# A change to a kernel

A Trainium2 kernel in Tile for eight cores. Each change is traced through the code before it is run; then its result is given, and at the end why.

## The reference

~~~python
import math
import jax, jax.numpy as jnp
from jax import lax
import numpy as np
D_MODEL = 1024
BATCH = 1
SEQ = 1024
DEPTH = 1
CHUNK = 64
Q_BLOCK = 128
MIX_WIDTH = D_MODEL
HG_WIDTH = MIX_WIDTH // 2
HG_HEADS = 4
HG_DK = HG_WIDTH // HG_HEADS
FOX_WIDTH = MIX_WIDTH - HG_WIDTH
FOX_HEADS = 8
FOX_DH = FOX_WIDTH // FOX_HEADS
IN_COLS = 4 * HG_WIDTH + 3 * FOX_WIDTH + FOX_HEADS
N_EXPERT_GROUPS = 4
EXPERTS_PER_GROUP = 4
N_EXPERTS = N_EXPERT_GROUPS * EXPERTS_PER_GROUP
TOP_K = 2
EXPERT_HIDDEN = D_MODEL // 2
NORM_EPS = 1e-6
NEG_INF = -1e30
kernel_name = "hybrid_hgrn2_fox_hiermoe_block"
def rms_norm(x, gain):
    xf = x.astype(jnp.float32)
    y = xf * lax.rsqrt(jnp.mean(xf * xf, axis=-1, keepdims=True) + NORM_EPS)
    return (y * gain.astype(jnp.float32)).astype(x.dtype)
def hgrn2_mixer(q_raw, f_raw, i_raw, g_raw, lower_bound, norm_gain):
    B, S, _ = q_raw.shape
    nc = S // CHUNK
    f32 = jnp.float32
    q = jax.nn.silu(q_raw.astype(f32))
    lb = lower_bound.astype(f32)
    f = lb + (1.0 - lb) * jax.nn.sigmoid(f_raw.astype(f32))
    log_f = jnp.log(f)
    k = 1.0 - f
    v = i_raw.astype(f32)
    def to_chunks(t):
        return t.reshape(B, nc, CHUNK, HG_HEADS, HG_DK).transpose(1, 0, 3, 2, 4)
    causal = jnp.tril(jnp.ones((CHUNK, CHUNK), dtype=bool))
    def step(state, inp):
        qc, kc, vc, lfc = inp
        b = jnp.cumsum(lfc, axis=2)
        o_inter = jnp.einsum('bhtk,bhkv->bhtv', qc * jnp.exp(b), state)
        diff = b[:, :, :, None, :] - b[:, :, None, :, :]
        decay = jnp.where(causal[:, :, None], jnp.exp(jnp.minimum(diff, 0.0)), 0.0)
        scores = jnp.einsum('bhtk,bhtsk,bhsk->bhts', qc, decay, kc)
        o_intra = jnp.einsum('bhts,bhsv->bhtv', scores, vc)
        b_last = b[:, :, -1:, :]
        new_state = (jnp.exp(b_last[:, :, 0, :])[..., None] * state
                     + jnp.einsum('bhsk,bhsv->bhkv', kc * jnp.exp(b_last - b), vc))
        return new_state, o_inter + o_intra
    s0 = jnp.zeros((B, HG_HEADS, HG_DK, HG_DK), f32)
    _, o = lax.scan(step, s0, (to_chunks(q), to_chunks(k), to_chunks(v), to_chunks(log_f)))
    o = o.transpose(1, 0, 3, 2, 4).reshape(B, S, HG_HEADS, HG_DK)
    o = rms_norm(o, norm_gain)
    o = o.reshape(B, S, HG_WIDTH) * jax.nn.silu(g_raw.astype(f32))
    return o.astype(q_raw.dtype)
def fox_mixer(q_raw, k_raw, v_raw, f_raw, f_bias, norm_gain):
    B, S, _ = q_raw.shape
    f32 = jnp.float32
    def heads(t):
        return t.astype(f32).reshape(B, S, FOX_HEADS, FOX_DH).transpose(0, 2, 1, 3)
    q = heads(q_raw) * (FOX_DH ** -0.5)
    k = heads(k_raw)
    v = heads(v_raw)
    log_f = jax.nn.log_sigmoid(f_raw.astype(f32) + f_bias.astype(f32))
    cum = jnp.cumsum(log_f, axis=1).transpose(0, 2, 1)
    key_pos = jnp.arange(S)
    def block(i):
        start = i * Q_BLOCK
        qb = lax.dynamic_slice_in_dim(q, start, Q_BLOCK, axis=2)
        cb = lax.dynamic_slice_in_dim(cum, start, Q_BLOCK, axis=2)
        logits = jnp.einsum('bhtd,bhsd->bhts', qb, k) + (cb[..., :, None] - cum[..., None, :])
        mask = (start + jnp.arange(Q_BLOCK))[:, None] >= key_pos[None, :]
        logits = jnp.where(mask, logits, NEG_INF)
        p = jax.nn.softmax(logits, axis=-1)
        return jnp.einsum('bhts,bhsd->bhtd', p, v)
    o = lax.map(block, jnp.arange(S // Q_BLOCK))
    o = o.transpose(1, 0, 3, 2, 4).reshape(B, S, FOX_HEADS, FOX_DH)
    o = rms_norm(o, norm_gain)
    return o.reshape(B, S, FOX_WIDTH).astype(q_raw.dtype)
def hier_moe(x, w_group, b_group, w_expert, b_expert, w_gate, w_up, w_down):
    B, S, D = x.shape
    t = x.reshape(-1, D)
    pg = jax.nn.softmax((t @ w_group + b_group).astype(jnp.float32), axis=-1)
    gsel = jnp.argmax(pg, axis=-1)
    pg_sel = jnp.max(pg, axis=-1)
    e_logits = (t @ w_expert + b_expert).astype(jnp.float32).reshape(-1, N_EXPERT_GROUPS, EXPERTS_PER_GROUP)
    e_logits = jnp.take_along_axis(e_logits, gsel[:, None, None], axis=1)[:, 0]
    pe = jax.nn.softmax(e_logits, axis=-1)
    top_p, top_i = lax.top_k(pe, TOP_K)
    top_p = top_p / jnp.sum(top_p, axis=-1, keepdims=True)
    expert_id = gsel[:, None] * EXPERTS_PER_GROUP + top_i
    weights = pg_sel[:, None] * top_p
    gates = jnp.sum(jax.nn.one_hot(expert_id, N_EXPERTS, dtype=jnp.float32) * weights[..., None], axis=1)
    gates = gates.astype(t.dtype)
    y = jnp.zeros_like(t)
    for e in range(N_EXPERTS):
        h = jax.nn.silu(t @ w_gate[e]) * (t @ w_up[e])
        y = y + gates[:, e:e + 1] * (h @ w_down[e])
    return y.reshape(B, S, D)
def setup_float32(seed: int = 0) -> dict:
    key = jax.random.key(0)
    ks = jax.random.split(key, 20)
    f32 = jnp.float32
    L, D = DEPTH, D_MODEL
    nrm = lambda k, shape, scale: jax.random.normal(k, shape, f32) * scale
    return {
        "x": jax.random.normal(ks[0], (BATCH, SEQ, D), f32),
        "attn_norm": 1.0 + nrm(ks[1], (L, D), 0.02),
        "w_in": nrm(ks[2], (L, D, IN_COLS), D ** -0.5),
        "hg_lb_logits": nrm(ks[3], (L + 1, HG_WIDTH), 0.5),
        "hg_norm": 1.0 + nrm(ks[4], (L, HG_DK), 0.02),
        "fox_f_bias": nrm(ks[5], (L, FOX_HEADS), 0.1),
        "fox_norm": 1.0 + nrm(ks[6], (L, FOX_DH), 0.02),
        "w_out": nrm(ks[7], (L, MIX_WIDTH, D), MIX_WIDTH ** -0.5),
        "ffn_norm": 1.0 + nrm(ks[8], (L, D), 0.02),
        "w_group": nrm(ks[9], (L, D, N_EXPERT_GROUPS), D ** -0.5),
        "b_group": nrm(ks[10], (L, N_EXPERT_GROUPS), 0.01),
        "w_expert": nrm(ks[11], (L, D, N_EXPERTS), D ** -0.5),
        "b_expert": nrm(ks[12], (L, N_EXPERTS), 0.01),
        "w_gate": nrm(ks[13], (L, N_EXPERTS, D, EXPERT_HIDDEN), D ** -0.5),
        "w_up": nrm(ks[14], (L, N_EXPERTS, D, EXPERT_HIDDEN), D ** -0.5),
        "w_down": nrm(ks[15], (L, N_EXPERTS, EXPERT_HIDDEN, D), EXPERT_HIDDEN ** -0.5),
        "final_norm": 1.0 + nrm(ks[16], (D,), 0.02),
    }
def reference_float32(x, attn_norm, w_in, hg_lb_logits, hg_norm, fox_f_bias, fox_norm, w_out, ffn_norm,
              w_group, b_group, w_expert, b_expert, w_gate, w_up, w_down, final_norm):
    lb_all = jnp.cumsum(jax.nn.softmax(hg_lb_logits.astype(jnp.float32), axis=0), axis=0)
    o0 = 0
    o1 = o0 + HG_WIDTH
    o2 = o1 + HG_WIDTH
    o3 = o2 + HG_WIDTH
    o4 = o3 + HG_WIDTH
    o5 = o4 + FOX_WIDTH
    o6 = o5 + FOX_WIDTH
    o7 = o6 + FOX_WIDTH
    h = x
    for l in range(DEPTH):
        xn = rms_norm(h, attn_norm[l])
        u = xn @ w_in[l]
        o_a = hgrn2_mixer(u[..., o0:o1], u[..., o1:o2], u[..., o2:o3], u[..., o3:o4],
                          lb_all[l], hg_norm[l])
        o_b = fox_mixer(u[..., o4:o5], u[..., o5:o6], u[..., o6:o7], u[..., o7:IN_COLS],
                        fox_f_bias[l], fox_norm[l])
        h = h + jnp.concatenate([o_a, o_b], axis=-1) @ w_out[l]
        h = h + hier_moe(rms_norm(h, ffn_norm[l]), w_group[l], b_group[l], w_expert[l], b_expert[l],
                         w_gate[l], w_up[l], w_down[l])
    return rms_norm(h, final_norm)
_drawn_inputs = setup_float32
def setup_float32(seed=0):
    import zlib
    import numpy as np
    out = dict(_drawn_inputs(seed))
    spreads = {}
    factors = {'hg_norm': 4.222,
     'fox_norm': 2.777,
     'ffn_norm': 2.704,
     'b_group': 4.358,
     'b_expert': 7.284,
     'final_norm': 2.861}
    for name, (base, spread) in spreads.items():
        noise = np.random.default_rng([zlib.crc32(name.encode()), seed]).standard_normal(out[name].shape)
        drawn = base * np.exp(spread * noise) if base else spread * noise
        out[name] = __import__('jax').numpy.asarray(drawn.astype(out[name].dtype))
    for name, factor in factors.items():
        out[name] = (out[name] * factor).astype(out[name].dtype)
    return out
def setup_inputs():
    return {k: jnp.asarray(v).astype(jnp.bfloat16) for k, v in setup_float32(0).items()}
def reference(**inputs):
    out = reference_float32(**{k: v.astype(jnp.float32) for k, v in inputs.items()})
    return jax.tree.map(lambda v: v.astype(jnp.bfloat16), out)
~~~

## The kernel

This version passes the check below. Parts that the changes do not touch are left out, as marked.

~~~python
import concourse.bass as bass
from concourse import mybir
from concourse.libnrt import CoreAddress
from concourse.replica_groups import get_dma_mask_from_physical, logical_to_physical_core_id
from concourse.kernels.custom_comms.mesh import tile_mesh_allgather_device, tile_mesh_alltoall_device
AX = ("core_a", "core_b", "hbm")
BF = mybir.dt.bfloat16
F16 = mybir.dt.float16
F32 = mybir.dt.float32
U32 = mybir.dt.uint32
I32 = mybir.dt.int32
U8 = mybir.dt.uint8
ACTF = mybir.ActivationFunctionType
ALU = mybir.AluOpType
AXL = mybir.AxisListType
EPS = 1e-6
CAP = 256
ECAP = 168
WIN = ((0, ECAP), (CAP - ECAP, CAP))
PCAP = 48
def input_shard_spec():
    return {
        "x": (None, AX, None),
    }
def kernel(tc, ins, outs):
    nc = tc.nc
    V, A, T, P_, S_ = nc.vector, nc.scalar, nc.tensor, nc.gpsimd, nc.sync
    G = [list(range(8))]
# ... lines 29 to 34 left out
    DI, DC, DR = mybir.DependencyInfo, mybir.DependencyClass, mybir.DependencyReason
    def after(inst, earlier, cls=DC.Sync):
        tc.add_manual_dep(inst.ins, earlier.ins.name, DI(cls, DR.DATA), reason="order")
    def queued(inst, earlier):
        after(inst, earlier, DC.NoSync)
    EXPLN = "natural_log_exp_and_others"
    pre0 = A.preload_act_table_set(EXPLN)
    perm_cm = tc.sbuf_pool(name="perm", bufs=1)
    perm = perm_cm.__enter__()
# ... lines 44 to 46 left out
    mix = mix_cm.__enter__()
    ET = mybir.EngineType
    sched = tc.manual_schedule(engines={ET.PE, ET.DVE, ET.Activation, ET.SP})
    sched.__enter__()
    def ps(shape=(128, 512), dt=F32):
        return psum.tile(list(shape), dt, name="ps", tag="A", bufs=8)
    def warm(rhs, n):
        pw = ps()
        for _ in range(n):
            T.matmul(pw[:, 0:rhs.shape[-1]], rhs[:, 0:128], rhs, start=True, stop=True)
    x_own = perm.tile([128, 1024], BF, name="x_own")
    S_.dma_start(out=x_own[:], in_=ins["x"][0])
    ag8 = mix.tile([128, 8], BF, name="ag8")
    lbl = perm.tile([128, 2], BF, name="lbl")
    whg = [mix.tile([128, 8, 128], BF, name="whg%d" % j) for j in range(2)]
    wvg = mix.tile([128, 8, 256], BF, name="wvg")
    wqk = mix.tile([128, 8, 128], BF, name="wqk")
    wvf = mix.tile([128, 8, 65], BF, name="wvf")
    fbias = perm.tile([128, 1], BF, name="fbias")
    ogain = perm.tile([128, 8], BF, name="ogain")
    fg8 = perm.tile([128, 8], BF, name="fg8")
    wo = perm.tile([128, 8, 1024], BF, name="wo")
    wr = perm.tile([128, 8, 24], BF, name="wr")
    rbias = perm.tile([128, 24], BF, name="rbias")
    ngain = perm.tile([128, 1024], BF, name="ngain")
    wg = perm.tile([128, 2, 8, 512], BF, name="wg")
    wu = perm.tile([128, 2, 8, 512], BF, name="wu")
    wd = perm.tile([128, 2, 4, 1024], BF, name="wd")
    def wcol(off, n):
        return w_in[:, ds(off, n)].rearrange("(a p) c -> p a c", p=128)
    with nc.allow_non_contiguous_dma(reason="per-channel vectors and column slices"):
        A.dma_start(out=ag8[:], in_=ins["attn_norm"][0].rearrange("(a p) -> p a", p=128))
        A.dma_start(out=lbl[:], in_=ins["hg_lb_logits"][:, ds(head * 128, 128)].rearrange("l p -> p l"))
# ... lines 80 to 96 left out
    NROW = 8 * PCAP + CAP
    PC = ((0, 512), (512, 256), (768, 256))
    yb = [nc.dram_tensor("yb%d" % n, (NROW, w), F16) for n, (c0, w) in enumerate(PC)]
    zrow = perm.tile([128, 512], F16, name="zrow")
    V.memset(zrow[:], 0.0)
    for n, (c0, w) in enumerate(PC):
# ... lines 103 to 106 left out
        with nc.allow_non_contiguous_dma(reason="per-channel vectors and column slices"):
# ... lines 108 to 130 left out
    ones_f = perm.tile([128, 512], F32, name="ones_f")
    P_.memset(ones_f[:], 1.0)
    eps_t = perm.tile([128, 1], F32, name="eps_t")
    P_.memset(eps_t[:], EPS)
    ident32 = perm.tile([128, 128], F32, name="ident32")
    P_.affine_select(out=ident32[:], in_=ones_f[:, 0:128], pattern=[[-1, 128]], compare_op=ALU.is_equal, fill=0.0,
                     base=0, channel_multiplier=1)
    ident = perm.tile([128, 128], F16, name="ident")
    V.tensor_copy(ident[:], ident32[:])
    warm(zrow[:], 8)
    xss = mix.tile([128, 2], F32, name="xss")
    xjk = mix.tile([128, 2, 512], F32, name="xjk", tag="t4")
    queued(A.activation(xjk[:, 0, :], x_own[:, 0:512], ACTF.Square, accum_out=xss[:, 0:1]), pre0)
    V.scalar_tensor_tensor(xjk[:, 1, :], x_own[:, 512:1024], 1.0, x_own[:, 512:1024], ALU.mult, ALU.mult, accum_out=xss[:, 1:2])
    xrs = mix.tile([128, 1], F32, name="xrs")
    xb = mix.tile([128, 1], F32, name="xb")
# ... lines 147 to 149 left out
    xn = mix.tile([128, 1024], F16, name="xn")
    xTs = [mix.tile([128, 4, 128], F16, name="xTs%d" % c) for c in range(2)]
    xTg = [mix.tile([128, 8, 4, 128], F16, name="xTg%d" % c) for c in range(2)]
    agf = mix.tile([128, 8], F32, name="agf")
    V.tensor_copy(agf[:], ag8[:])
    fbf = mix.tile([128, 1], F32, name="fbf")
# ... lines 156 to 163 left out
    with tc.collective(replica_groups=G, shared_outs=[xTg[0][:], xTg[1][:]], sems=2) as cc:
        incs = [cc.remote_dma_broadcast_einops(xTg[c][:], xTs[c][:], remote_sem=cc.sems[c], repeat="R p k f -> S p R k f")
                for c in range(2)]
        trig0 = cc.triggers[0]
        for c in range(2):
            cc.wait_inc(cc.sems[c], incs[c], acquire=[xTg[c][:]])
    later_loads(trig0)
    warm(zrow[:], 5)
    identb = perm.tile([128, 128], BF, name="identb")
    V.tensor_copy(identb[:], ident32[:])
    xTo = perm.tile([128, 8, 128], BF, name="xTo")
# ... lines 175 to 178 left out
    lb = perm.tile([128, 1], F32, name="lb")
    oml = perm.tile([128, 1], F32, name="oml")
    dl = perm.tile([128, 1], F32, name="dl")
    V.tensor_sub(dl[:], lbl[:, 1:2], lbl[:, 0:1])
    V.tensor_scalar(dl[:], dl[:], 85.0, None, ALU.min)
    el_ = perm.tile([128, 1], F32, name="el_")
# ... lines 185 to 189 left out
    zero32 = perm.tile([128, 128], F32, name="zero32")
    P_.memset(zero32[:], 0.0)
    mask_ts = perm.tile([128, 128], BF, name="mask_ts")
    P_.affine_select(out=mask_ts[:], in_=zero32[:], pattern=[[-1, 128]], compare_op=ALU.is_ge, fill=-1e30, base=0,
                     channel_multiplier=1)
    mask_st = perm.tile([128, 128], BF, name="mask_st")
    P_.affine_select(out=mask_st[:], in_=zero32[:], pattern=[[1, 128]], compare_op=ALU.is_ge, fill=-1e30, base=0,
                     channel_multiplier=-1)
    tri_incl = perm.tile([128, 128], F32, name="tri_incl")
    P_.affine_select(out=tri_incl[:], in_=ones_f[:, 0:128], pattern=[[1, 128]], compare_op=ALU.is_ge, fill=0.0, base=0,
                     channel_multiplier=-1)
    tri_strict = perm.tile([128, 128], F16, name="tri_strict")
    V.tensor_sub(tri_strict[:], tri_incl[:], ident32[:])
    ones16 = perm.tile([128, 128], F16, name="ones16")
    V.tensor_copy(ones16[:], ones_f[:, 0:128])
    Qa = mix.tile([128, 1024], F16, name="Qa")
    Ka = mix.tile([128, 1024], F16, name="Ka")
# ... lines 207 to 211 left out
    Va = mix.tile([128, 8, 65], F16, name="Va")
    P_.memset(Va[:, :, 64:65], 1.0)
    par = perm.tile([128, 8], F32, name="par")
    P_.iota(par[:], pattern=[[0, 4], [1, 2]], base=0, channel_multiplier=0, allow_small_or_imprecise_dtypes=True)
    def level_mask(nm, w):
        m = perm.tile([128, 128], F32, name="lm32_" + nm)
        cur = perm.tile([128, 128], F32, name="lmc_" + nm)
        B = 2 * w if nm != "base" else 8
# ... lines 220 to 231 left out
        m8 = perm.tile([128, 4, 128], U8, name="lm8_" + nm)
# ... lines 233 to 235 left out
    St = mix.tile([128, 4, 128], F16, name="St")
    P_.memset(St[:], 0.0)
    io4 = perm.tile([128, 16], F32, name="io4")
    P_.iota(io4[:], pattern=[[1, 16]], base=0, channel_multiplier=0, allow_small_or_imprecise_dtypes=True)
    meta = perm.tile([128, 8, 6], F16, name="meta")
    P_.iota(meta[:, :, 0], pattern=[[128, 8]], base=0, channel_multiplier=1, allow_small_or_imprecise_dtypes=True)
    P_.memset(meta[:, :, 1], 1.0)
    blk = perm.tile([128, 8], F32, name="blk")
    P_.iota(blk[:], pattern=[[PCAP, 8]], base=0, channel_multiplier=0, allow_small_or_imprecise_dtypes=True)
    seg = perm.tile([128, 24], F16, name="seg")
    base16 = perm.tile([128, 24], F16, name="base16")
    neg16 = perm.tile([128, 128], F16, name="neg16")
# ... lines 248 to 254 left out
    ioc = perm.tile([128, CAP], F16, name="ioc")
    P_.iota(ioc[:], pattern=[[1, CAP]], base=1, channel_multiplier=0, allow_small_or_imprecise_dtypes=True)
    cst = perm.tile([128, 3, 8, 16], F16, name="cst")
    P_.iota(cst[:], pattern=[[1, 3], [0, 8], [3, 16]], base=1, channel_multiplier=0, allow_small_or_imprecise_dtypes=True)
    trash = perm.tile([128, 2], F32, name="trash")
    P_.iota(trash[:], pattern=[[128, 2]], base=8 * PCAP, channel_multiplier=1, allow_small_or_imprecise_dtypes=True)
    lgt = perm.tile([128, 24], F32, name="lgt")
    P_.memset(rbias[:, 4:8], -3e38)
    P_.memset(wr[:, :, 4:8], 0.0)
    def xt(k, r0, n):
        return xTg[k // 4][:, r0:r0 + n, k % 4, :]
# ... lines 266 to 271 left out
    def proj_q(j, c):
        if c == 0:
            pq[j] = ps()
        xh = xTg[c][:, ds(half * 4, 4), :, :]
        for k in range(4):
            T.matmul(pq[j][:], whg[j][:, c * 4 + k, :], xh[:, :, k, :], start=(c == 0 and k == 0), stop=(c == 1 and k == 3))
    def proj_qk(cb, c):
        if c == 0:
            pqk[cb] = ps()
        for k in range(c * 4, c * 4 + 4):
            T.matmul(pqk[cb][:], wqk[:, k, :], xt(k, cb * 4, 4), start=(k == 0), stop=(k == 7))
    def proj_v(c):
        pv[c] = ps((128, 4, 65))
        for t in range(4):
            for k in range(8):
                T.matmul(pv[c][:, t, :], xTg[k // 4][:, c * 4 + t, k % 4, :], wvf[:, k, :], start=(k == 0), stop=(k == 7))
    def vg_mm(t):
        if t % 2 == 0:
            pvg[t // 2] = ps((128, 2, 256))
        for k in range(8):
            T.matmul(pvg[t // 2][:, t % 2, :], xTg[k // 4][:, ds(half * 4 + t, 1), k % 4, :].rearrange("p a f -> p (a f)"),
                     wvg[:, k, :], start=(k == 0), stop=(k == 7))
    V.tensor_copy(fbf[:], fbias[:])
    e2 = mix.tile([128, 2, 512], F32, name="e2", tag="t4")
    sg = mix.tile([128, 512], F32, name="sg")
    lf = mix.tile([128, 512], F32, name="lf")
    b = mix.tile([128, 512], F32, name="b")
    k16 = mix.tile([128, 512], F16, name="k16")
    q16 = mix.tile([128, 512], F16, name="q16")
    z = mix.tile([128, 8], F32, name="z")
    az = mix.tile([128, 8], F32, name="az")
    lg = mix.tile([128, 8], F32, name="lg")
    inc = mix.tile([128, 8], F32, name="inc")
    hl = mix.tile([128, 8, 2], F16, name="hl")
    ncum = mix.tile([128, 8], F32, name="ncum")
    vg = mix.tile([128, 4, 256], F16, name="vg")
    mx2 = mix.tile([128, 2, 8], F32, name="mx2")
    nm16 = mix.tile([128, 8], F16, name="nm16")
    PT = mix.tile([128, 36, 128], F16, name="PT")
    lsum = mix.tile([128, 8], F32, name="lsum")
    fss = mix.tile([128, 8], F32, name="fss")
    fsq = mix.tile([128, 8, 64], F32, name="fsq")
    osf = perm.tile([128, 8, 64], F16, name="osf")
    b4 = b[:].rearrange("p (a c) -> p a c", c=128)
    bst = mix.tile([128, 4], F32, name="bst")
    dd = mix.tile([128, 2, 4, 128], F32, name="dd")
    ee = mix.tile([128, 2, 512], F16, name="ee")
    kk = mix.tile([128, 512], F16, name="kk")
    qq = mix.tile([128, 512], F16, name="qq")
    dec = mix.tile([128, 4], F32, name="dec")
    dec0 = mix.tile([128, 4], F32, name="dec0")
    kt = mix.tile([128, 512], F16, name="kt")
    sl_ = mix.tile([128, 4, 128], F32, name="sl_")
    send16 = mix.tile([128, 128], F16, name="send16")
    ev = mix.tile([128, 8, 128], F16, name="ev")
    qb, kb = lf, sg
    qb16 = mix.tile([128, 512], BF, name="qb16")
    kb16 = mix.tile([128, 512], BF, name="kb16")
    gx = mix.tile([128, 4, 128], F32, name="gx")
    sin = mix.tile([128, 128], F32, name="sin")
    sf = mix.tile([128, 4, 128], F16, name="sf")
    hss = mix.tile([128, 4], F32, name="hss")
    hsq = mix.tile([128, 128], F32, name="hsq")
    osh = perm.tile([128, 8, 128], F16, name="osh")
    orh = perm.tile([128, 8, 128], F16, name="orh")
    orf = perm.tile([128, 8, 64], F16, name="orf")
# ... lines 338 to 341 left out
    def fox_max_mm(j, i):
        n = (j + 1) * 128
        c0, c1 = i * 512, min(n, i * 512 + 512)
        last = c1 == n
        pl = pl_[j, i] = ps()
        T.matmul(pl[:, 0:c1 - c0], Qa[0:66, j * 128:n], Ka[0:66, c0:c1], start=True, stop=not last)
        if last:
            T.matmul(pl[:, j * 128 - c0:n - c0], identb[:], mask_ts[:], start=False, stop=True)
    def fox_max_red(j, i):
        n = min((j + 1) * 128 - i * 512, 512)
        V.reduce_max(mx2[:, i, j:j + 1], pl_[j, i][:, 0:n], axis=AXL.X)
    def fox_row_mm(c):
        pm = pm_[c] = ps()
        for j in range(4):
            T.matmul(pm[96:97, j * 128:(j + 1) * 128], nm16[:, c * 4 + j:c * 4 + j + 1], ident[:], start=True, stop=True)
    def fox_exp_mm(j, i0):
        n, i1 = (j + 1) * 128, min(j + 1, i0 + 4)
        pl = pl_["x", j, i0] = ps((128, 4, 128))
        for i in range(i0, i1):
            T.matmul(pl[:, i - i0, :], Ka[0:97, i * 128:(i + 1) * 128], Qa[0:97, j * 128:n], start=True, stop=i < j)
            if i == j:
                T.matmul(pl[:, i - i0, :], identb[:], mask_st[:], start=False, stop=True)
    def fox_exp_act(j, i0):
        o, i1 = j * (j + 1) // 2, min(j + 1, i0 + 4)
        A.activation(PT[:, o + i0:o + i1, :], pl_["x", j, i0][:, 0:i1 - i0, :], ACTF.Exp)
    def fox_pv(j):
        o = j * (j + 1) // 2
        c, t = j // 4, j % 4
        if t == 0:
            pf_[c] = ps((128, 4, 65))
        for i in range(j + 1):
            T.matmul(pf_[c][:, t, :], PT[:, o + i, :], Va[:, i, :], start=(i == 0), stop=(i == j))
    lev = {}
    def lev_d(w, eng=V):
        nb = 512 // (2 * w)
        bb = b[:].rearrange("p (n w) -> p n w", w=2 * w)
        d = e2[:, 1, :] if w == 64 else mix.tile([128, 512], F32, name="d", tag="d", bufs=3)[:]
        dv = d.rearrange("p (n w) -> p n w", w=2 * w)
        ref = bb[:, :, w - 1:w].broadcast_to((128, nb, w))
        lev[w] = d
        return [eng.tensor_sub(dv[:, :, 0:w], ref, bb[:, :, 0:w]), eng.tensor_sub(dv[:, :, w:2 * w], bb[:, :, w:2 * w], ref)]
    def lev_ex(w):
        ex = mix.tile([128, 512], F16, name="ex", tag="ex", bufs=4)
        A.activation(ex[:], lev[w], ACTF.Exp)
        lev[w] = ex
    def lev_qk(w):
        q_v = q16[:].rearrange("p (n w) -> p n w", w=2 * w)
        k_v = k16[:].rearrange("p (n w) -> p n w", w=2 * w)
        qk = mix.tile([128, 512], F16, name="qk", tag="qk", bufs=4)
        qv = qk[:].rearrange("p (n w) -> p n w", w=2 * w)
        ev_ = lev[w][:].rearrange("p (n w) -> p n w", w=2 * w)
        V.tensor_mul(qv[:, :, 0:w], ev_[:, :, 0:w], k_v[:, :, 0:w])
        V.tensor_mul(qv[:, :, w:2 * w], ev_[:, :, w:2 * w], q_v[:, :, w:2 * w])
        lev[w] = qk
    def lev_mm(w):
        qk = lev[w]
        pS = ps((128, 4, 128))
        for j in range(4):
            T.matmul(pS[:, j, :], qk[:, j * 128:(j + 1) * 128], qk[:, j * 128:(j + 1) * 128], start=True, stop=True)
        lev[w] = pS
    def lev_st(w):
        pS = lev[w]
        if w == 64:
            A.copy(St[0:64, :, 64:128], pS[0:64, :, 64:128])
        elif w == 32:
            A.copy(St[0:32, :, 32:64], pS[0:32, :, 32:64])
            A.copy(St[64:96, :, 96:128], pS[64:96, :, 96:128])
        else:
            V.copy_predicated(St[:], masks["base" if w == 4 else str(w)][:], pS[:])
    pool_last = []
    def pool_chain(insts):
        for i_ in insts if isinstance(insts, list) else [insts]:
            if pool_last:
                queued(i_, pool_last.pop())
            pool_last.append(i_)
    b8 = b[:].rearrange("p (n w) -> p n w", w=8)
    d8 = mix.tile([128, 512], F32, name="d8")
    prev = (pid + 7) % 8
    flag = perm.tile([128, 1], F32, name="flag")
# ... lines 421 to 558 left out
    fox_max_red(1, 0)
    A.activation(gx[:], gx[:], ACTF.Ln, bias=1.0)
    fox_exp_mm(7, 0)
    fox_exp_mm(5, 0)
# ... lines 563 to 565 left out
    fox_exp_mm(4, 0)
    A.activation(gx[:], gx[:], ACTF.Exp, scale=-1.0)
    lev_st(16)
    fox_exp_act(4, 4)
# ... lines 570 to 573 left out
    V.tensor_scalar(nm16[:, 0:4], mx2[:, 0, 0:4], -1.0 / 64.0, None, ALU.mult)
    tile_mesh_allgather_device(tc, ev[:], send16[:], "R p f -> S p R f", replica_groups=G)
    fox_exp_mm(6, 0)
    fox_exp_act(4, 0)
# ... lines 578 to 598 left out
    for j in range(4):
        A.activation(hsq[:], po[:, j, :], ACTF.Square, accum_out=hss[:, j:j + 1])
    fox_pv(6)
    fox_exp_act(2, 0)
    fox_pv(7)
    A.activation(hss[:], hss[:], ACTF.Ln, bias=eps_t[:], scale=1.0 / 128.0)
    V.tensor_copy(lsum[:, 4:8], pf_[1][:, :, 64])
    A.activation(hss[:], hss[:], ACTF.Exp, scale=-0.5)
    fox_exp_mm(3, 0)
    V.scalar_tensor_tensor(lsum[:, 4:8], lsum[:, 4:8], EPS, lsum[:, 4:8], ALU.mult, ALU.mult)
    fox_exp_act(1, 0)
    fox_exp_act(0, 0)
# ... lines 611 to 613 left out
    fox_pv(2)
    A.activation(fsq[:, 4:8, :], pf_[1][:, :, 0:64], ACTF.Square)
    fox_pv(3)
    for j in range(4):
        V.scalar_tensor_tensor(osh[:, ds(half * 4 + j, 1), :].rearrange("p a f -> p (a f)"), po[:, j, :], hss[:, j:j + 1],
                               gx[:, j, :], ALU.mult, ALU.mult)
    V.reduce_sum(fss[:, 4:8], fsq[:, 4:8, :], axis=AXL.X)
    A.activation(fsq[:, 0:4, :], pf_[0][:, :, 0:64], ACTF.Square)
    V.tensor_copy(lsum[:, 0:4], pf_[0][:, :, 64])
    V.scalar_tensor_tensor(fss[:, 4:8], fss[:, 4:8], 1.0 / 64.0, lsum[:, 4:8], ALU.mult, ALU.add)
    V.scalar_tensor_tensor(lsum[:, 0:4], lsum[:, 0:4], EPS, lsum[:, 0:4], ALU.mult, ALU.mult)
    A.activation(fss[:, 4:8], fss[:, 4:8], ACTF.Ln)
    V.reduce_sum(fss[:, 0:4], fsq[:, 0:4, :], axis=AXL.X)
    A.activation(fss[:, 4:8], fss[:, 4:8], ACTF.Exp, scale=-0.5)
    V.scalar_tensor_tensor(fss[:, 0:4], fss[:, 0:4], 1.0 / 64.0, lsum[:, 0:4], ALU.mult, ALU.add)
    A.activation(fss[:, 0:4], fss[:, 0:4], ACTF.Ln)
    V.tensor_mul(osf[:, 4:8, :], pf_[1][:, :, 0:64], fss[:, 4:8].rearrange("p (a c) -> p a c", c=1).broadcast_to((128, 4, 64)))
    A.activation(fss[:, 0:4], fss[:, 0:4], ACTF.Exp, scale=-0.5)
    V.tensor_mul(osf[:, 0:4, :], pf_[0][:, :, 0:64], fss[:, 0:4].rearrange("p (a c) -> p a c", c=1).broadcast_to((128, 4, 64)))
    pwr = ps()
    for k in range(6):
        T.matmul(pwr[:], zrow[:, 0:128], zrow[:], start=True, stop=True)
    wr16 = perm.tile([128, 8, 24], F16, name="wr16")
    P_.tensor_mul(wr16[:], wr[:], fg8[:].rearrange("p (k a) -> p k a", a=1).broadcast_to((128, 8, 24)))
    woT = perm.tile([128, 8, 128], BF, name="woT")
    pwo = ps((128, 8, 128), BF)
    for k in range(8):
        T.transpose(pwo[:, k, :], wo[:, ds(pid, 1), k * 128:(k + 1) * 128].rearrange("p a f -> p (a f)"), identb[:])
    A.copy(woT[:], pwo[:])
    HC = ((0, 512), (512, 768), (768, 1024))
    phs = [ps((128, c1 - c0)) for c0, c1 in HC]
    for m, (c0, c1) in enumerate(HC):
        T.matmul(phs[m][:], identb[:], x_own[:, c0:c1], start=True, stop=False)
    for k in range(8):
        T.matmul(pwr[:, 0:24], woT[:, k, :], wr16[:, k, :], start=(k == 0), stop=(k == 7))
    wor = perm.tile([128, 24], F16, name="wor")
    wora = perm.tile([128, 8, 24], F16, name="wora")
    with tc.collective(replica_groups=G, shared_outs=[orh[:], orf[:], wora[:]], sems=3) as cc:
        i0 = cc.remote_dma_broadcast_einops(orh[:], osh[:], remote_sem=cc.sems[0], rearrange="R P S F -> S P R F")
        i1 = cc.remote_dma_broadcast_einops(orf[:], osf[:], remote_sem=cc.sems[1], rearrange="R P S F -> S P R F")
        cc.wait_inc(cc.sems[0], i0, acquire=[orh[:]])
        oc = perm.tile([128, 1024], F16, name="oc")
        oT = [perm.tile([128, 2, 128], F16, name="oT%d" % k) for k in range(4)]
        ogf = perm.tile([128, 2], F32, name="ogf")
        V.tensor_copy(ogf[:, 0:1], ogain[:, 0:1])
        V.tensor_copy(ogf[:, 1:2], ogain[:, 4:5])
        V.tensor_copy(oc[:, 0:512].rearrange("p (h f) -> p h f", f=128),
                      orh[:].rearrange("p (h s) f -> p h s f", s=2)[:, :, ds(quad, 1), :].rearrange("p h s f -> p h (s f)"))
        V.tensor_copy(wor[:], pwr[:, 0:24])
        i2 = cc.remote_dma_broadcast_einops(wora[:], wor[:], remote_sem=cc.sems[2], repeat="R p f -> S p R f")
        cc.wait_inc(cc.sems[1], i1, acquire=[orf[:]])
        cc.wait_inc(cc.sems[2], i2, acquire=[wora[:]])
    pts = [ps((128, 2, 128), F16), ps((128, 2, 128), F16)]
    for k in range(4):
        T.transpose(pts[k // 2][:, k % 2, :], oc[:, k * 128:(k + 1) * 128], ident[:])
    A.mul(oT[0][:], pts[0][:], ogf[:, 0:1])
    V.tensor_scalar(oT[1][:], pts[1][:], ogf[:, 0:1], None, ALU.mult)
    def out_mm(m, k0):
        for k in range(k0, k0 + 4):
            T.matmul(phs[m][:], oT[k // 2][:, k % 2, :], wo[:, k, slice(*HC[m])], start=False, stop=(k == 7))
    out_mm(0, 0)
    for k in range(4):
        T.transpose(pts[k // 2][:, k % 2, :], orf[:, 2 * k:2 * k + 2, :].rearrange("p a f -> p (a f)"), ident[:])
    A.mul(oT[2][:], pts[0][:], ogf[:, 1:2])
    V.tensor_scalar(oT[3][:], pts[1][:], ogf[:, 1:2], None, ALU.mult)
    out_mm(1, 0)
    out_mm(2, 0)
    mix_cm.__exit__(None, None, None)
    moe_cm = tc.sbuf_pool(name="moe", bufs=1)
    moe = moe_cm.__enter__()
    h = perm.tile([128, 1024], F32, name="h")
    h16 = perm.tile([128, 1024], F16, name="h16")
    hs2 = perm.tile([128, 3], F32, name="hs2")
    hb = perm.tile([128, 1], F32, name="hb")
    junk = perm.tile([128, 512], F32, name="junk")
    td = nc.dram_tensor("td", (1024, 1024), F16)
    fgf = perm.tile([128, 8], F32, name="fgf")
    V.tensor_copy(fgf[:], fg8[:])
    with tc.collective(replica_groups=G, shared_outs=[td[:, :]], sems=2) as cc:
        incs = []
        for n in range(2):
            sl = slice(n * 512, (n + 1) * 512)
            for m in ((0,), (1, 2))[n]:
                out_mm(m, 4)
                A.activation(junk[:, 0:HC[m][1] - HC[m][0]], phs[m][:], ACTF.Square, accum_out=hs2[:, m:m + 1])
                V.tensor_copy(h16[:, slice(*HC[m])], phs[m][:])
                if m == 0:
                    V.tensor_scalar(hb[:], hs2[:, 0:1], 1.0 / 1024.0, EPS, ALU.mult, ALU.add)
            incs.append(cc.remote_dma_broadcast_einops(td[:, sl].rearrange("(r p) f -> p r f", p=128), h16[:, sl],
                                                       remote_sem=cc.sems[n], repeat="R p f -> S p R f"))
        tdtrig = cc.triggers[1]
        tc.declare_no_dep(tdtrig.ins, cc.triggers[0].ins, reason="columns")
        for n in range(2):
            cc.wait_inc(cc.sems[n], incs[n], acquire=[td[:, n * 512:(n + 1) * 512]])
    plg = ps((128, 24))
    for k in range(8):
        T.matmul(plg[:], xTo[:, k, :], wr16[:, k, :], start=(k == 0), stop=False)
    for k in range(8):
        T.matmul(plg[:], oT[k // 2][:, k % 2, :], wora[:, k, :], start=False, stop=(k == 7))
    V.scalar_tensor_tensor(hb[:], hs2[:, 1:2], 1.0 / 1024.0, hb[:], ALU.mult, ALU.add)
    rec = perm.tile([128, 17], F32, name="rec")
    gates = rec[:, 0:16]
    rs = rec[:, 16:17]
    rs_ = perm.tile([128, 1], F32, name="rs_")
    A.activation(rs_[:], hs2[:, 2:3], ACTF.Ln, bias=hb[:], scale=1.0 / 1024.0)
    A.activation(rs, rs_[:], ACTF.Exp, scale=-0.5)
    warm(zrow[:], 20)
    V.scalar_tensor_tensor(lgt[:], plg[:], rs, rbias[:], ALU.mult, ALU.add)
    g8 = perm.tile([128, 8], F32, name="g8")
    gi = perm.tile([128, 8], U32, name="gi")
    V.max(g8[:], lgt[:, 0:8])
    ngm = perm.tile([128, 1], F32, name="ngm")
    V.tensor_scalar(ngm[:], g8[:, 0:1], -1.0, None, ALU.mult)
    gex = perm.tile([128, 4], F32, name="gex")
    gsum = perm.tile([128, 1], F32, name="gsum")
    A.activation(gex[:], lgt[:, 0:4], ACTF.Exp, bias=ngm[:], accum_out=gsum[:])
    V.max_index(gi[:], g8[:], lgt[:, 0:8])
    gif = perm.tile([128, 1], F32, name="gif")
    V.tensor_copy(gif[:], gi[:, 0:1])
    pen = perm.tile([128, 4], F32, name="pen")
    V.tensor_scalar(pen[:], io4[:, 0:4], gif[:], -1e30, ALU.not_equal, ALU.mult)
    es = perm.tile([128, 4, 4], F32, name="es")
    V.tensor_add(es[:], lgt[:, 8:24].rearrange("p (g e) -> p g e", e=4),
                 pen[:].rearrange("p (g e) -> p g e", e=1).broadcast_to((128, 4, 4)))
    e8 = perm.tile([128, 8], F32, name="e8")
    ei = perm.tile([128, 8], U32, name="ei")
    V.max(e8[:], es[:].rearrange("p g e -> p (g e)"))
    de = perm.tile([128, 1], F32, name="de")
# ... lines 742 to 744 left out
    eif = perm.tile([128, 2], F32, name="eif")
    V.tensor_copy(eif[:], ei[:, 0:2])
    den = perm.tile([128, 1], F32, name="den")
    V.scalar_tensor_tensor(den[:], de[:], 1.0, gsum[:], ALU.add, ALU.mult)
    wts = perm.tile([128, 2], F32, name="wts")
    V.reciprocal(wts[:, 0:1], den[:])
    V.tensor_mul(wts[:, 1:2], wts[:, 0:1], de[:])
    gt2 = perm.tile([128, 16], F32, name="gt2")
# ... lines 753 to 755 left out
    gall = perm.tile([128, 8, 17], F32, name="gall")
    with tc.collective(replica_groups=G, shared_outs=[gall[:]], sems=1, stream="g") as cc:
        i0 = cc.remote_dma_broadcast_einops(gall[:], rec[:], remote_sem=cc.sems[0], repeat="R p f -> S p R f")
        queued(cc.triggers[0], tdtrig)
        cc.wait_inc(cc.sems[0], i0, acquire=[gall[:]])
    for m in range(3):
        queued(V.tensor_copy(h[:, slice(*HC[m])], phs[m][:]), gdone)
    gm = gall[:, :, ds(pid * 2, 2)]
    used = perm.tile([128, 2, 8], F16, name="used")
    V.tensor_scalar(used[:].rearrange("p e b -> p b e"), gm, 0.0, None, ALU.is_gt)
    m3 = perm.tile([128, 3, 8], F16, name="m3")
# ... lines 767 to 769 left out
    exi = perm.tile([128, 24], F16, name="exi")
    V.tensor_tensor_scan(exi[:], seg[:], m3f, 0.0, ALU.mult, ALU.add)
    ex16 = perm.tile([128, 24], F16, name="ex16")
    V.tensor_sub(ex16[:], exi[:], m3f)
    um16 = perm.tile([128, 8], F16, name="um16")
# ... lines 775 to 783 left out
    mid = perm.tile([128, 1], F32, name="mid")
    V.tensor_scalar(mid[:], pp[:, 32:33], float(CAP - ECAP), None, ALU.max)
    z3 = perm.tile([128, 3, 8], F32, name="z3")
    V.tensor_mul(z3[:, 0:2], pp[:, 0:16].rearrange("p (c b) -> p c b", b=8), m3[:, 0:2])
    V.scalar_tensor_tensor(z3[:, 2], pp[:, 16:24], mid[:], m3[:, 2], ALU.add, ALU.mult)
    posm = perm.tile([128, 8], F32, name="posm")
    V.tensor_add(posm[:], z3[:, 0], z3[:, 1])
    V.tensor_add(posm[:], posm[:], z3[:, 2])
    Pm = perm.tile([128, 8, CAP], F16, name="Pm")
    gidx = perm.tile([128, 2], I32, name="gidx")
    xr = moe.tile([128, 2, 1024], F16, name="xr")
    pti = [ps((128, 1)), ps((128, 1))]
    def place(eng, t):
        return eng.tensor_scalar(Pm[:, t, :], ioc[:], posm[:, t:t + 1], None, ALU.is_equal)
    def gather(st):
        V.tensor_copy(gidx[:, st:st + 1], pti[st][:])
        return P_.indirect_dma_start(out=xr[:, st, :], out_offset=None, in_=td[:, :],
                                     in_offset=bass.IndirectOffsetOnAxis(ap=gidx[:, st:st + 1], axis=0))
    poolp = place(P_, 7)
    m23 = P_.tensor_copy(meta[:, :, 2:4], gm)
    m5 = P_.tensor_copy(meta[:, :, 5], gall[:, :, 16])
    queued(m23, poolp)
    queued(m5, m23)
    for t in range(7):
        place(V, t)
    for i, t in enumerate((0, 1, 2, 3, 4, 7, 5, 6)):
        if i == 3:
            warm(zrow[:], 1)
# ... lines 812 to 814 left out
    dr = perm.tile([128, 8], F32, name="dr")
    V.tensor_scalar(dr[:], pp[:, 24:32], float(PCAP), 8.0 * PCAP, ALU.is_ge, ALU.mult)
    dr1 = perm.tile([128, 8], F32, name="dr1")
    V.tensor_add(dr1[:], pp[:, 24:32], blk[:])
    gat0 = gather(0)
    queued(gat0, m5)
    gat1 = gather(1)
    queued(gat1, gat0)
    V.tensor_tensor(meta[:, :, 4], dr1[:], dr[:], ALU.max)
    for o, src in chunks[12:]:
        after(S_.dma_start(out=o, in_=src), gat1)
# ... lines 826 to 830 left out
    gs = moe.tile([128, 2, 6], F32, name="gs")
    V.tensor_copy(gs[:], pi[:])
    dg = moe.tile([128, 2, 128], F16, name="dg")
    for st in range(2):
        V.tensor_scalar(dg[:, st, :], ident[:], gs[:, st, 5:6], None, ALU.mult)
    sidx = moe.tile([128, 2], I32, name="sidx")
    tmp2 = moe.tile([128, 2], F32, name="tmp2")
# ... lines 838 to 840 left out
    pre1 = A.preload_act_table_set("silu_and_others")
    queued(pre1, de_exp)
    xg = moe.tile([128, 8, CAP], F16, name="xg")
    fgb = fgf[:].rearrange("p (k a) -> p k a", a=1)
# ... lines 845 to 852 left out
    ue16 = moe.tile([128, 9, 16], F16, name="ue16")
# ... lines 854 to 856 left out
    ua16 = moe.tile([128, 9, 8], F16, name="ua16")
    uev = ue16[:].rearrange("p b (c e) -> p b c e", e=2)
    V.tensor_max(ua16[:], uev[:, :, :, 0], uev[:, :, :, 1])
    hT = moe.tile([128, 2, 4, CAP], F16, name="hT")
    V.memset(hT[:, 0, :, ECAP:CAP], 0.0)
    V.memset(hT[:, 1, :, 0:CAP - ECAP], 0.0)
    def arrive_rows():
        po_ = moe.tile([128, 8], F32, name="po_")
        ppo = ps((128, 8))
        T.matmul(ppo[:], tri_strict[:], ua16[:, 8, :], start=True, stop=True)
        V.scalar_tensor_tensor(po_[:], ppo[:], 1.0, ua16[:, 8, :], ALU.add, ALU.mult)
        V.tensor_scalar(po_[:], po_[:], fit[:], None, ALU.mult)
        SelT = moe.tile([128, 3, 8, 16], F16, name="SelT")
        for j in range(3):
            V.tensor_tensor(SelT[:, j], cst[:, j], po_[:].rearrange("p (c a) -> p c a", a=1).broadcast_to((128, 8, 16)), ALU.is_equal)
        return SelT
    Sel = moe.tile([128, 3, 128], F16, name="Sel")
    def arrive_sel(SelT):
        psl = ps((128, 3, 128), F16)
        for j in range(3):
            T.transpose(psl[:, j, :], SelT[:, j].rearrange("p c a -> p (c a)"), ident[:])
        V.tensor_copy(Sel[:], psl[:])
    for e in range(2):
        for m in range(4):
            if e == 0 and m == 2:
# ... lines 882 to 884 left out
                cnt = moe.tile([128, 40], F32, name="cnt")
# ... lines 886 to 894 left out
                big = moe.tile([128, 1], F32, name="big")
                V.reduce_max(big[:], cnt[:], axis=AXL.X)
                over = moe.tile([128, 1], I32, name="over")
                V.tensor_scalar(over[:], big[:], 0.0, None, ALU.is_gt)
                fit = moe.tile([128, 1], F32, name="fit")
# ... lines 900 to 911 left out
            sgm = moe.tile([128, ECAP], F32, name="sgm", bufs=2)
            lsilu = A.activation(sgm[:], pg_[:], ACTF.Silu)
            V.tensor_mul(hT[:, e, m, slice(*WIN[e])], sgm[:], pu_[:])
        if e == 0:
            rv = nc.values_load(over[0:1, 0:1], min_val=0, max_val=1)
            with tc.If(rv > 0) as branch:
                tF = moe.tile([128, 8, 128], F16, name="tF")
# ... lines 919 to 922 left out
                wgf = moe.tile([128, 8, 512], BF, name="wgf")
                wuf = moe.tile([128, 8, 512], BF, name="wuf")
                wdf = moe.tile([128, 4, 1024], BF, name="wdf")
                with tc.For_i(0, 16, 1) as e:
# ... lines 927 to 935 left out
                    sf_ = moe.tile([128, 512], F32, name="sf_")
                    A.activation(sf_[:], pg_[:], ACTF.Silu, scale=rs)
                    hF = moe.tile([128, 512], F16, name="hF")
# ... lines 939 to 942 left out
                    hFT = moe.tile([128, 4, 128], F16, name="hFT")
# ... lines 944 to 952 left out
    yrecv = [moe.tile([128, 3, w], F16, name="yrecv%d" % n) for n, (c0, w) in enumerate(PC)]
    sc = []
    exch_cm = tc.collective(replica_groups=G, shared_outs=[y[:] for y in yrecv], sems=3)
    cc = exch_cm.__enter__()
    for n, (c0, w) in enumerate(PC):
        for st in range(2):
            yd = moe.tile([128, w], F16, name="yd%d" % w, tag="yd", bufs=6)
            y0 = moe.tile([128, w], F32, name="y0%d" % w, tag="y0", bufs=2)
# ... lines 961 to 975 left out
    incs = []
    for n, (c0, w) in enumerate(PC):
# ... lines 978 to 984 left out
    for n in range(3):
        cc.wait_inc(cc.sems[n], incs[n], acquire=[yrecv[n][:]])
    exch_cm.__exit__(None, None, None)
    hf = moe.tile([128, 1024], F32, name="hf")
    hfn = moe.tile([128, 1024], F32, name="hfn")
    hs3 = moe.tile([128, 3], F32, name="hs3")
    hb3 = moe.tile([128, 1], F32, name="hb3")
    for n, (c0, w) in enumerate(PC):
        sl = slice(c0, c0 + w)
        py = ps((128, w))
# ... lines 995 to 1006 left out
    rf = moe.tile([128, 1], F32, name="rf")
    A.activation(rf[:], hs3[:, 2:3], ACTF.Ln, bias=hb3[:], scale=1.0 / 1024.0)
    A.activation(rf[:], rf[:], ACTF.Exp, scale=-0.5)
    NP, W = 4, 256
    fin = [moe.tile([128, W], BF, name="fin%d" % i) for i in range(NP)]
    oall = [moe.tile([128, 8, W], BF, name="oall%d" % i) for i in range(NP)]
# ... lines 1013 to 1018 left out
    with tc.collective(replica_groups=G, shared_outs=[o[:] for o in oall], sems=NP, stream="out") as cc:
        for arm in tc.SwitchCoreId([mybir.EngineType.Pool], n=512):
# ... lines 1021 to 1027 left out
            if rank == 0:
                total = sum(bin(get_dma_mask_from_physical(p, phys[0])).count("1") for p in phys)
                for i in range(NP):
                    cc.wait_inc(cc.sems[i], total, acquire=[oall[i][:]])
    for i in range(NP):
        S_.dma_start(out=outs[0][0].rearrange("(r p) f -> p r f", p=128)[:, :, i * W:(i + 1) * W], in_=oall[i][:])
# ... lines 1034 to 1038 left out
~~~

## The check

Each version is built for the chip and then run in the instruction-level simulator with its race detector on. The run must end, and the outputs must be finite and agree with the reference within bounds. A version can fail by a data race, a semaphore race, a deadlock, NaN or inf, wrong values, a read of memory that it has not written, or a refusal by the build. The simulator fills memory that was never written with NaN and refuses most reads of bytes that still belong to an earlier tile. Tile gives a tile its slot at its first write; tiles of one tag take their slots in the order in which the code first writes them, while other ready work may be reordered; a deadlock over slots is found when the kernel is built.

## Change 1, to the kernel above

~~~diff
--- before.py
+++ after.py
@@ -635,39 +635,39 @@
         T.matmul(pwr[:], zrow[:, 0:128], zrow[:], start=True, stop=True)
     wr16 = perm.tile([128, 8, 24], F16, name="wr16")
     P_.tensor_mul(wr16[:], wr[:], fg8[:].rearrange("p (k a) -> p k a", a=1).broadcast_to((128, 8, 24)))
-    woT = perm.tile([128, 8, 128], BF, name="woT")
+    woT = mix.tile([128, 8, 128], BF, name="woT")
     pwo = ps((128, 8, 128), BF)
     for k in range(8):
         T.transpose(pwo[:, k, :], wo[:, ds(pid, 1), k * 128:(k + 1) * 128].rearrange("p a f -> p (a f)"), identb[:])
     A.copy(woT[:], pwo[:])
-    HC = ((0, 512), (512, 768), (768, 1024))
+    HC = ((0, 256), (256, 512), (512, 768), (768, 1024))
     phs = [ps((128, c1 - c0)) for c0, c1 in HC]
     for m, (c0, c1) in enumerate(HC):
         T.matmul(phs[m][:], identb[:], x_own[:, c0:c1], start=True, stop=False)
-    for k in range(8):
-        T.matmul(pwr[:, 0:24], woT[:, k, :], wr16[:, k, :], start=(k == 0), stop=(k == 7))
     wor = perm.tile([128, 24], F16, name="wor")
     wora = perm.tile([128, 8, 24], F16, name="wora")
     with tc.collective(replica_groups=G, shared_outs=[orh[:], orf[:], wora[:]], sems=3) as cc:
         i0 = cc.remote_dma_broadcast_einops(orh[:], osh[:], remote_sem=cc.sems[0], rearrange="R P S F -> S P R F")
         i1 = cc.remote_dma_broadcast_einops(orf[:], osf[:], remote_sem=cc.sems[1], rearrange="R P S F -> S P R F")
         cc.wait_inc(cc.sems[0], i0, acquire=[orh[:]])
-        oc = perm.tile([128, 1024], F16, name="oc")
+        oc = perm.tile([128, 512], F16, name="oc")
         oT = [perm.tile([128, 2, 128], F16, name="oT%d" % k) for k in range(4)]
         ogf = perm.tile([128, 2], F32, name="ogf")
         V.tensor_copy(ogf[:, 0:1], ogain[:, 0:1])
         V.tensor_copy(ogf[:, 1:2], ogain[:, 4:5])
         V.tensor_copy(oc[:, 0:512].rearrange("p (h f) -> p h f", f=128),
                       orh[:].rearrange("p (h s) f -> p h s f", s=2)[:, :, ds(quad, 1), :].rearrange("p h s f -> p h (s f)"))
+        pts = [ps((128, 2, 128), F16), ps((128, 2, 128), F16)]
+        for k in range(4):
+            T.transpose(pts[k // 2][:, k % 2, :], oc[:, k * 128:(k + 1) * 128], ident[:])
+        for k in range(8):
+            T.matmul(pwr[:, 0:24], woT[:, k, :], wr16[:, k, :], start=(k == 0), stop=(k == 7))
+        A.mul(oT[0][:], pts[0][:], ogf[:, 0:1])
+        V.tensor_scalar(oT[1][:], pts[1][:], ogf[:, 0:1], None, ALU.mult)
         V.tensor_copy(wor[:], pwr[:, 0:24])
         i2 = cc.remote_dma_broadcast_einops(wora[:], wor[:], remote_sem=cc.sems[2], repeat="R p f -> S p R f")
         cc.wait_inc(cc.sems[1], i1, acquire=[orf[:]])
         cc.wait_inc(cc.sems[2], i2, acquire=[wora[:]])
-    pts = [ps((128, 2, 128), F16), ps((128, 2, 128), F16)]
-    for k in range(4):
-        T.transpose(pts[k // 2][:, k % 2, :], oc[:, k * 128:(k + 1) * 128], ident[:])
-    A.mul(oT[0][:], pts[0][:], ogf[:, 0:1])
-    V.tensor_scalar(oT[1][:], pts[1][:], ogf[:, 0:1], None, ALU.mult)
     def out_mm(m, k0):
         for k in range(k0, k0 + 4):
             T.matmul(phs[m][:], oT[k // 2][:, k % 2, :], wo[:, k, slice(*HC[m])], start=False, stop=(k == 7))
@@ -676,46 +676,53 @@
         T.transpose(pts[k // 2][:, k % 2, :], orf[:, 2 * k:2 * k + 2, :].rearrange("p a f -> p (a f)"), ident[:])
     A.mul(oT[2][:], pts[0][:], ogf[:, 1:2])
     V.tensor_scalar(oT[3][:], pts[1][:], ogf[:, 1:2], None, ALU.mult)
-    out_mm(1, 0)
-    out_mm(2, 0)
+    for m in (1, 2, 3):
+        out_mm(m, 0)
     mix_cm.__exit__(None, None, None)
     moe_cm = tc.sbuf_pool(name="moe", bufs=1)
     moe = moe_cm.__enter__()
-    h = perm.tile([128, 1024], F32, name="h")
+    h = moe.tile([128, 1024], F32, name="h")
     h16 = perm.tile([128, 1024], F16, name="h16")
-    hs2 = perm.tile([128, 3], F32, name="hs2")
-    hb = perm.tile([128, 1], F32, name="hb")
+    hs2 = perm.tile([128, 4], F32, name="hs2")
+    sqj = moe.tile([128, 1024], BF, name="sqj")
     junk = perm.tile([128, 512], F32, name="junk")
     td = nc.dram_tensor("td", (1024, 1024), F16)
     fgf = perm.tile([128, 8], F32, name="fgf")
     V.tensor_copy(fgf[:], fg8[:])
-    with tc.collective(replica_groups=G, shared_outs=[td[:, :]], sems=2) as cc:
+    TC = ((0, 512), (512, 768), (768, 1024))
+    hb = [perm.tile([128, 1], F32, name="hb%d" % m) for m in range(3)]
+    with tc.collective(replica_groups=G, shared_outs=[td[:, :]], sems=3) as cc:
         incs = []
+        for m in range(4):
+            hsl = slice(*HC[m])
+            out_mm(m, 4)
+            if m < 2:
+                V.tensor_copy(h16[:, hsl], phs[m][:])
+            A.activation(sqj[:, hsl], phs[m][:], ACTF.Square, accum_out=hs2[:, m:m + 1])
+            if m == 0:
+                V.tensor_scalar(hb[0][:], hs2[:, 0:1], 1.0 / 1024.0, EPS, ALU.mult, ALU.add)
+            elif m < 3:
+                V.scalar_tensor_tensor(hb[m][:], hs2[:, m:m + 1], 1.0 / 1024.0, hb[m - 1][:], ALU.mult, ALU.add)
+            if m >= 2:
+                V.tensor_copy(h16[:, hsl], phs[m][:])
+        for n, (c0, c1) in enumerate(TC):
+            incs.append(cc.remote_dma_broadcast_einops(td[:, c0:c1].rearrange("(r p) f -> p r f", p=128), h16[:, c0:c1],
+                                                       remote_sem=cc.sems[n], repeat="R p f -> S p R f"))
+        tdtrig, tdlast = cc.triggers[1], cc.triggers[2]
         for n in range(2):
-            sl = slice(n * 512, (n + 1) * 512)
-            for m in ((0,), (1, 2))[n]:
-                out_mm(m, 4)
-                A.activation(junk[:, 0:HC[m][1] - HC[m][0]], phs[m][:], ACTF.Square, accum_out=hs2[:, m:m + 1])
-                V.tensor_copy(h16[:, slice(*HC[m])], phs[m][:])
-                if m == 0:
-                    V.tensor_scalar(hb[:], hs2[:, 0:1], 1.0 / 1024.0, EPS, ALU.mult, ALU.add)
-            incs.append(cc.remote_dma_broadcast_einops(td[:, sl].rearrange("(r p) f -> p r f", p=128), h16[:, sl],
-                                                       remote_sem=cc.sems[n], repeat="R p f -> S p R f"))
-        tdtrig = cc.triggers[1]
-        tc.declare_no_dep(tdtrig.ins, cc.triggers[0].ins, reason="columns")
-        for n in range(2):
-            cc.wait_inc(cc.sems[n], incs[n], acquire=[td[:, n * 512:(n + 1) * 512]])
+            tc.declare_no_dep(cc.triggers[n + 1].ins, cc.triggers[n].ins, reason="columns")
+        for n, (c0, c1) in enumerate(TC):
+            cc.wait_inc(cc.sems[n], incs[n], acquire=[td[:, c0:c1]])
     plg = ps((128, 24))
     for k in range(8):
         T.matmul(plg[:], xTo[:, k, :], wr16[:, k, :], start=(k == 0), stop=False)
     for k in range(8):
         T.matmul(plg[:], oT[k // 2][:, k % 2, :], wora[:, k, :], start=False, stop=(k == 7))
-    V.scalar_tensor_tensor(hb[:], hs2[:, 1:2], 1.0 / 1024.0, hb[:], ALU.mult, ALU.add)
     rec = perm.tile([128, 17], F32, name="rec")
     gates = rec[:, 0:16]
     rs = rec[:, 16:17]
     rs_ = perm.tile([128, 1], F32, name="rs_")
-    A.activation(rs_[:], hs2[:, 2:3], ACTF.Ln, bias=hb[:], scale=1.0 / 1024.0)
+    A.activation(rs_[:], hs2[:, 3:4], ACTF.Ln, bias=hb[2][:], scale=1.0 / 1024.0)
     A.activation(rs, rs_[:], ACTF.Exp, scale=-0.5)
     warm(zrow[:], 20)
     V.scalar_tensor_tensor(lgt[:], plg[:], rs, rbias[:], ALU.mult, ALU.add)
@@ -757,8 +764,9 @@
     with tc.collective(replica_groups=G, shared_outs=[gall[:]], sems=1, stream="g") as cc:
         i0 = cc.remote_dma_broadcast_einops(gall[:], rec[:], remote_sem=cc.sems[0], repeat="R p f -> S p R f")
         queued(cc.triggers[0], tdtrig)
+        queued(tdlast, cc.triggers[0])
         cc.wait_inc(cc.sems[0], i0, acquire=[gall[:]])
-    for m in range(3):
+    for m in range(4):
         queued(V.tensor_copy(h[:, slice(*HC[m])], phs[m][:]), gdone)
     gm = gall[:, :, ds(pid * 2, 2)]
     used = perm.tile([128, 2, 8], F16, name="used")
~~~

### Trace

1. Hunks in order.
- `woT` moves from `perm` to `mix`.
- `HC` goes from three pieces to four, so `phs` holds four PSUM tiles of tag "A".
- `oc` shrinks from 1024 to 512 columns.
- The `pts` transposes, the `pwr[:, 0:24]` matmuls and the first two `oT` writes move inside the orh/orf/wora collective.
- `out_mm` runs for m = 1, 2, 3.
- `h` moves to `moe`, `sqj` is new in `moe`, `hs2` gets 4 columns, and `hb` becomes a list of three.
- The td collective has 3 semaphores and the column split `TC`. `tdtrig` is trigger 1, `tdlast` trigger 2.
- `rs_` reads `hs2[:, 3:4]` and `hb[2]`.
- `queued(tdlast, cc.triggers[0])` is added, and the `h` copy loop runs to 4.

2. Does `woT` outlive its pool? It is written by `A.copy(woT[:], pwo[:])` and read by the eight `pwr[:, 0:24]` matmuls. Both are traced before `mix_cm.__exit__`, and the pool is open at the first write. No printed line reads `woT` after that. Whatever `moe` tile lands on those bytes depends on the release, which follows the PE reads.

3. Space per partition. `perm` loses `woT` 2048 B, half of `oc` 1024 B and `h` 4096 B, and gains two small `hb` tiles and one `hs2` column. `mix` gains 2048 B, and `moe` gains 4096 + 2048 B. Perm plus mix falls by about 5 KiB and perm plus moe by about 1 KiB, so space does not grow on either side.

4. PSUM slots. Is there a build-time deadlock with 8 slots? First writes run pwr, pwo, phs0 to phs3, pts0, pts1: exactly eight.
- For `pts1` to get a slot, the older `pf_`, `po` and `pl` tiles must be gone. Their readers (`osf` muls, `osh` products, `fsq` squares) stand earlier on DVE and ACT and need no later PE work.
- `pwo` is freed by `A.copy(woT...)`, which waits only for transposes already issued.
- `plg` then needs a ninth allocation. `pwo` is free, and `pwr` is free after `V.tensor_copy(wor[:], pwr[:, 0:24])`.
- The `warm(zrow[:], 20)` tile takes another slot; `pts0` and `pts1` are free after `oT[2]` and `oT[3]`.
- The four `phs` tiles stay until the `h` copies, traced before `pp` and `pti`. Even with strict rotation, the tile after `pw` takes the slot of `phs0`, whose last reader is that copy, waiting on `gdone`. `gdone` lies in left-out lines; the printed use puts it among the gate work. No cycle shows.

5. Accumulation in banks. `pwr` gets six whole-bank `start=True, stop=True` matmuls, then a group on columns 0:24 whose k = 0 starts afresh. Each `phs[m]` has its own bank, since PSUM tiles are padded to one. Its group is opened by the identity matmul with `start=True`, continued at k 0–3 and closed at k = 7 with `stop=True`. The Trainium skill's PSUM page says a second start in the same bank and quadrant would clear an open group's bits; the interleaved groups sit in different banks, so none is hit.

6. Moved transposes on PE. Does `pwr` now wait on something that waits on it? The transposes read `oc`, which waits for `orh`, that is, every core's i0. Broadcast i2 sends `wor`, which reads `pwr`. No core's i0 depends on i2, because `osh` is finished before. In the earlier text `wor` already followed the `oc` copy on DVE. Across eight cores: i0 everywhere, then oc, transposes, pwr, wor, i2. That chain is acyclic. The second transposes into `pts` follow the reads by `A.mul(oT[0]...)` and the `oT[1]` op, tracked as write-after-read.

7. `oc` at 512 columns: writes use 0:512, and transposes use k*128 up to 3*128+128 = 512. In bounds. The second half of the channels comes from `orf` directly.

8. Statistics, by hand.
- m = 0: `hb[0] = hs2[0]/1024 + EPS`.
- m = 1: `hb[1] = hs2[1]/1024 + hb[0]`.
- m = 2: `hb[2] = hs2[2]/1024 + hb[1]`.
- m = 3: only `hs2[3]`. Then `Ln(hs2[3]/1024 + hb[2])` and Exp at -0.5.

The sum covers 0:256, 256:512, 512:768 and 768:1024 once each. Every `hb` and `hs2` column is written before its read. `sqj` is bf16, but `accum_out` is fp32, and the activation-table page says the accumulator adds the fp32 results, so the rounding of `sqj` does not enter. Nothing printed reads `sqj`.

9. Bank sharing in the loop. For m < 2 DVE copies `phs[m]` while ACT squares it, and for m >= 2 the order flips. Both read one bank; the PSUM page says read with read collides too. The two engines touch the same tile, and Tile serialises a same-bank pair of two engines within a tensor. The order therefore follows the text: no race.

10. `sqj` as an early writer into old `mix` bytes. Could it overwrite a tile still in use? The activation at m = 0 follows `mix_cm.__exit__`. `mix` tiles such as `gx`, `fsq` and `woT` have last readers earlier in program text on DVE, ACT or PE. `osh`, `osf`, `orh` and `orf`, still in flight or read late, are in `perm`. `xTs` and `send16` are sources of exchanges traced earlier, and their releases depend on all accessors. Nothing there waits for ACT's later work.

11. td exchange. Pieces 0:512, 512:768 and 768:1024 map to sems 0, 1 and 2, each with its own wait, so no increment can satisfy another wait. Trigger 0 reads `h16[:, 0:512]`, written at m = 0 and 1; triggers 1 and 2 read m = 2 and m = 3. All copies are traced before the calls. The no-dep pairs are (1,0) and (2,1); pair (2,0) stays undeclared, which at most adds a forward order. The gathers read `td[:, :]` after three acquires spanning 0:1024.

12. The new edge: does `queued(tdlast, cc.triggers[0])` close a loop? `tdlast` now follows the gall trigger, which follows `rec` and `tdtrig`. `rec` comes from `hs2`, `hb`, `plg`, `wora` and the gate chain; none reads td. The waits for td acquire columns that the triggers write, and the earlier need for `declare_no_dep` shows those writes are tracked, so the third wait should stand after `tdlast`. Pool is not among the manually scheduled engines, so a backward-in-text edge can be honoured. gall uses stream "g", td the default one. How the builder places a collective's own entry and wait instructions is not printed; no printed line makes the gall trigger wait on td.

13. `h` copies: four pieces tile 0:1024, and `h` sits in `moe` while it is open. For hb, hs2 and HC, no printed line keeps the old shape.

14. Weighing: no place led to a failure. The riskiest access is the `tdlast` order against gall; it is closed by `rec` taking no data from td and by the separate `stream="g"`. Next is the exact eight-slot PSUM fit, closed by `A.copy(woT[:], pwo[:])` freeing `pwo`. The forecast is a pass; a hang around `tdlast` is the leading alternative.

Verdict before the run: it passes the check (chance of passing: 77 in 100).

### Result

The version passed the check.

## Why change 1 passed

A near version gave wrong values:

~~~text
AssertionError: relative error 3.926814e-01 > 2e-2
assert 0.39268142569745673 < 0.02
~~~

From that version to this one:

~~~diff
--- before.py
+++ after.py
@@ -677,5 +677,5 @@
     A.mul(oT[2][:], pts[0][:], ogf[:, 1:2])
     V.tensor_scalar(oT[3][:], pts[1][:], ogf[:, 1:2], None, ALU.mult)
-    for m in (2, 3):
+    for m in (1, 2, 3):
         out_mm(m, 0)
     mix_cm.__exit__(None, None, None)
~~~

The place most easily broken is the split of `HC` from three pieces to four. Every column piece needs its first half product, `out_mm(m, 0)` for k = 0 to 3, as well as its second, `out_mm(m, 4)`. In the new version piece 0 gets it from `out_mm(0, 0)`, and pieces 1, 2 and 3 from `for m in (1, 2, 3):` / `out_mm(m, 0)`. The loop `for m in range(4):` then adds k = 4 to 7 to all four.

The near version differs in one line, `for m in (2, 3):`. There `phs[1]`, columns 256:512, holds `x_own` plus the k = 4 to 7 products; `oT[0]` and `oT[1]` never reach it. The group is still opened by the identity matmul and closed by `stop=(k == 7)`, so bank, flags and dependencies are all legal and only the number is wrong. A quarter of the residual stream, and through `hs2[:, 1:2]` the row scale, go wrong: relative error 3.926814e-01 against 2e-2.

The deciding rule comes from the code: each `phs[m]` must receive k = 0 to 7. The message gives only the size of the error; the changed line ties it to the cause.

On a chip. No chip run of this version is shown, and a pass in the simulator leaves that open.

The trace in hindsight. The pass came as forecast. Step 5 decides it: it says of each `phs[m]` that the group is "continued at k 0–3 and closed at k = 7", which is what the near version breaks for m = 1. It asserts this without setting `out_mm(0, 0)` and `for m in (1, 2, 3)` side by side; only step 1 mentions the loop. Step 8 counted the four statistics pieces correctly, but statistics do not show that the sums are complete.

Step 4 on `gdone` rests on left-out lines, and step 12 leaves open how the builder places the collective's own instructions. The pass settles both doubts for build and simulator: no slot deadlock, no loop through `tdlast`. By default `cc.wait_inc` executes nothing and holds no engine; it makes this core's later reads and writes of the acquired columns wait for the count. That supports step 12's conclusion, but the "third wait" that "should stand after `tdlast`" is no instruction that has to be placed there.

To carry over. When a change re-splits the columns of an accumulation whose K range is issued from several places, list for each piece every call that adds to it and check that together they cover the whole K range: a missing call that neither opens nor closes the group leaves a legal, finite, wrong sum.
